# Repacking the four heads' attention scores into three PSUM banks and running the suffix sums as split float32r matmuls

A Trainium2 kernel in raw Bass, reviewed for correctness before it was run.

## The reference

~~~python
import jax, jax.numpy as jnp
from jax import lax
import numpy as np
D_MODEL = 2048
BATCH = 1
SEQ = 256
DEPTH = 2
N_A_LAYERS = DEPTH // 2
N_B_LAYERS = DEPTH - N_A_LAYERS
POOL_WINDOWS = (2, 4, 8, 16)
N_POOL_GROUPS = len(POOL_WINDOWS)
POOL_GROUP_DIM = D_MODEL // N_POOL_GROUPS
HEAD_DIM = 128
N_HEADS = D_MODEL // HEAD_DIM
Q_BLOCK = 128
N_GROUPS = 4
EXPERTS_PER_GROUP = 4
N_EXPERTS = N_GROUPS * EXPERTS_PER_GROUP
TOP_K_IN_GROUP = 2
D_FF_EXPERT = D_MODEL // 4
EPS = 1e-6
kernel_name = "hybrid_pool_stickbreak_hmoe"
def rmsnorm(x, g):
    xf = x.astype(jnp.float32)
    y = xf * lax.rsqrt(jnp.mean(xf * xf, axis=-1, keepdims=True) + EPS)
    return (y * g.astype(jnp.float32)).astype(x.dtype)
def pool_mixer(x, pool_w, pool_scale):
    B, S, D = x.shape
    xf = x.reshape(B, S, N_POOL_GROUPS, POOL_GROUP_DIM).astype(jnp.float32)
    csum = jnp.cumsum(xf, axis=1)
    pos = jnp.arange(S)
    outs = []
    for gi, w in enumerate(POOL_WINDOWS):
        c = csum[:, :, gi]
        c_prev = jnp.pad(c, ((0, 0), (w, 0), (0, 0)))[:, :S]
        cnt = jnp.minimum(pos + 1, w).astype(jnp.float32)[None, :, None]
        outs.append((c - c_prev) / cnt - xf[:, :, gi])
    pooled = jnp.stack(outs, axis=2).astype(x.dtype)
    y = jnp.einsum("bsgc,gcd->bsgd", pooled, pool_w).reshape(B, S, D)
    return y * pool_scale
def head_rms(x, g):
    xf = x.astype(jnp.float32)
    y = xf * lax.rsqrt(jnp.mean(xf * xf, axis=-1, keepdims=True) + EPS)
    return (y * g.astype(jnp.float32)).astype(x.dtype)
def shared_kv(h, kv_norm, w_kv, k_norm):
    B, S, D = h.shape
    kv = rmsnorm(h, kv_norm) @ w_kv
    k, v = jnp.split(kv, 2, axis=-1)
    k = head_rms(k.reshape(B, S, N_HEADS, HEAD_DIM), k_norm)
    v = v.reshape(B, S, N_HEADS, HEAD_DIM)
    return k.transpose(0, 2, 1, 3), v.transpose(0, 2, 1, 3)
def stick_breaking(q, k, v):
    S = q.shape[2]
    scale = HEAD_DIM ** -0.5
    outs = []
    for b0 in range(0, S, Q_BLOCK):
        n_k = b0 + Q_BLOCK
        qb = q[:, :, b0:n_k]
        kb = k[:, :, :n_k]
        vb = v[:, :, :n_k]
        z = jnp.einsum("bhqd,bhkd->bhqk", qb, kb).astype(jnp.float32) * scale
        t_pos = b0 + jnp.arange(Q_BLOCK)
        s_pos = jnp.arange(n_k)
        causal = s_pos[None, :] < t_pos[:, None]
        log_keep = jnp.where(causal, jax.nn.log_sigmoid(-z), 0.0)
        after = lax.cumsum(log_keep, axis=3, reverse=True) - log_keep
        a = jnp.where(causal, jnp.exp(jax.nn.log_sigmoid(z) + after), 0.0)
        outs.append(jnp.einsum("bhqk,bhkd->bhqd", a.astype(vb.dtype), vb))
    return jnp.concatenate(outs, axis=2)
def stick_breaking_layer(x, k, v, w_q, q_norm, w_o):
    B, S, D = x.shape
    q = head_rms((x @ w_q).reshape(B, S, N_HEADS, HEAD_DIM), q_norm)
    o = stick_breaking(q.transpose(0, 2, 1, 3), k, v)
    return o.transpose(0, 2, 1, 3).reshape(B, S, D) @ w_o
def hier_moe(x, w_grp, b_grp, w_rt, b_rt, w_gate, w_up, w_down):
    B, S, D = x.shape
    T = B * S
    xt = x.reshape(T, D)
    grp_logits = (xt @ w_grp + b_grp).astype(jnp.float32)
    grp_prob = jax.nn.softmax(grp_logits, axis=-1)
    g_idx = jnp.argmax(grp_logits, axis=-1)
    g_w = jnp.take_along_axis(grp_prob, g_idx[:, None], axis=-1)
    exp_logits = (jnp.einsum("td,gde->tge", xt, w_rt) + b_rt).astype(jnp.float32)
    sel = jnp.take_along_axis(exp_logits, g_idx[:, None, None], axis=1)[:, 0]
    top_v, top_i = lax.top_k(sel, TOP_K_IN_GROUP)
    top_w = jax.nn.softmax(top_v, axis=-1) * g_w
    within = jnp.sum(jax.nn.one_hot(top_i, EXPERTS_PER_GROUP, dtype=jnp.float32)
                     * top_w[..., None], axis=1)
    gate = (jax.nn.one_hot(g_idx, N_GROUPS, dtype=jnp.float32)[:, :, None]
            * within[:, None, :]).reshape(T, N_EXPERTS).astype(x.dtype)
    h = jax.nn.silu(jnp.einsum("td,edf->tef", xt, w_gate)) * jnp.einsum("td,edf->tef", xt, w_up)
    y = jnp.einsum("tef,efd->td", h * gate[:, :, None], w_down)
    return y.reshape(B, S, D)
def setup_inputs(seed: int = 0) -> dict:
    key = jax.random.key(seed)
    ks = jax.random.split(key, 20)
    f32 = jnp.float32
    D, C, HD, F = D_MODEL, POOL_GROUP_DIM, HEAD_DIM, D_FF_EXPERT
    def nrm(k, shape, fan_in):
        return jax.random.normal(k, shape, f32) * fan_in ** -0.5
    def gain(k, shape):
        return 1.0 + 0.05 * jax.random.normal(k, shape, f32)
    return {
        "x": jax.random.normal(ks[0], (BATCH, SEQ, D), f32),
        "norm_mix": gain(ks[1], (DEPTH, D)),
        "norm_ffn": gain(ks[2], (DEPTH, D)),
        "pool_w": nrm(ks[3], (N_A_LAYERS, N_POOL_GROUPS, C, C), C),
        "pool_scale": gain(ks[4], (N_A_LAYERS, D)),
        "kv_norm": gain(ks[5], (D,)),
        "w_kv": nrm(ks[6], (D, 2 * D), D),
        "k_norm": gain(ks[7], (HD,)),
        "w_q": nrm(ks[8], (N_B_LAYERS, D, D), D),
        "q_norm": gain(ks[9], (N_B_LAYERS, HD)),
        "w_o": nrm(ks[10], (N_B_LAYERS, D, D), D),
        "moe_w_grp": nrm(ks[11], (DEPTH, D, N_GROUPS), D),
        "moe_b_grp": 0.01 * jax.random.normal(ks[12], (DEPTH, N_GROUPS), f32),
        "moe_w_rt": nrm(ks[13], (DEPTH, N_GROUPS, D, EXPERTS_PER_GROUP), D),
        "moe_b_rt": 0.01 * jax.random.normal(ks[14], (DEPTH, N_GROUPS, EXPERTS_PER_GROUP), f32),
        "moe_w_gate": nrm(ks[15], (DEPTH, N_EXPERTS, D, F), D),
        "moe_w_up": nrm(ks[16], (DEPTH, N_EXPERTS, D, F), D),
        "moe_w_down": nrm(ks[17], (DEPTH, N_EXPERTS, F, D), F),
    }
def reference(x, norm_mix, norm_ffn, pool_w, pool_scale, kv_norm, w_kv, k_norm,
              w_q, q_norm, w_o, moe_w_grp, moe_b_grp, moe_w_rt, moe_b_rt,
              moe_w_gate, moe_w_up, moe_w_down):
    h = x
    k = v = None
    for i in range(DEPTH):
        if i < N_A_LAYERS:
            h = h + pool_mixer(rmsnorm(h, norm_mix[i]), pool_w[i], pool_scale[i])
        else:
            j = i - N_A_LAYERS
            if j == 0:
                k, v = shared_kv(h, kv_norm, w_kv, k_norm)
            h = h + stick_breaking_layer(rmsnorm(h, norm_mix[i]), k, v,
                                         w_q[j], q_norm[j], w_o[j])
        h = h + hier_moe(rmsnorm(h, norm_ffn[i]), moe_w_grp[i], moe_b_grp[i],
                         moe_w_rt[i], moe_b_rt[i], moe_w_gate[i], moe_w_up[i],
                         moe_w_down[i])
    return h
_drawn_inputs = setup_inputs
def setup_inputs(seed=0):
    import zlib
    import numpy as np
    out = dict(_drawn_inputs(seed))
    spreads = {}
    factors = {'k_norm': 3.891, 'q_norm': 3.918, 'moe_b_grp': 5.177, 'moe_b_rt': 4.401}
    for name, (base, spread) in spreads.items():
        noise = np.random.default_rng([zlib.crc32(name.encode()), seed]).standard_normal(out[name].shape)
        drawn = base * np.exp(spread * noise) if base else spread * noise
        out[name] = __import__('jax').numpy.asarray(drawn.astype(out[name].dtype))
    for name, factor in factors.items():
        out[name] = (out[name] * factor).astype(out[name].dtype)
    return out
~~~

## The kernel before

This version passed the check below.

Parts that the change does not touch are left out, as marked.

~~~python
from contextlib import ExitStack
import numpy as np
import concourse.bass as bass
from concourse import mybir
F32 = mybir.dt.float32
BF16 = mybir.dt.bfloat16
I32 = mybir.dt.int32
ALU = mybir.AluOpType
ACT = mybir.ActivationFunctionType
AX_X = mybir.AxisListType.X
P = 128
SEQ = 256
D = 2048
NT = SEQ // P
KD = D // P
NG = 4
GD = D // NG
WINDOWS = (2, 4, 8, 16)
HD = 128
NH = D // HD
HG = NH // NG
EXP = 16
EPG = EXP // NG
FF = 512
KF = FF // P
CAP = 64
NPAIR = EXP // 2
NBLK = 4
BLK = D // NBLK
SLOTS = 12
PAIR_SLOTS = 2 * SLOTS
EXTRA = 5
EARLY = 2
WIDE = SLOTS + EXTRA
PEELED = 3
AHEAD = PEELED * PAIR_SLOTS
FIRST = WIDE + EARLY
EARLY_LOADS = (6, 7)
ROUND = [m for m in range(FIRST) if m not in EARLY_LOADS]
BEFORE = {m: m - WIDE if m - FIRST >= WIDE else ROUND[m - FIRST] for m in range(FIRST, AHEAD)}
# ... lines 41 to 44 left out
PLACES = {m: place_of(m) for m in range(AHEAD)}
EXTRA_USES = [sum(1 for m in range(AHEAD) if PLACES[m] == ("extra", j)) for j in range(EXTRA)] + [1] * EARLY
def use_of(m):
    return 1 + use_of(BEFORE[m]) if m in BEFORE else 0
OLD_XR = 18
ISSUE_ORDER = [[0, 1, 2, 3, 4, 5, 8, 9, 10, 11, 12, *EARLY_LOADS, 13, 14, 15, 16, 17, OLD_XR],
               [OLD_XR, 0, 1, 2, 3, 4, 5, 8, 9, 10, 11, 12, *EARLY_LOADS, 13, 14, 15, 16, 17]]
MOE_SLOTS = NPAIR * PAIR_SLOTS - sum(EXTRA_USES)
UNIT_BUFS = 3
EPS = 1e-6
BIG = 1e30
F32R = mybir.dt.float32r
ZC = SEQ + P
C_ID, C_TRI, C_IOTA = 0, 128, 256
C_TIE = C_IOTA + CAP
C_STACK = C_TIE + 16
C_EARLY = C_STACK + 20
C_NSUF, C_NONE, C_ADD = C_EARLY, C_EARLY + 128, C_EARLY + 256
C_END = C_ADD + ZC
REACH = 16
BAND = P + REACH + P
V_MIX, V_Q, V_KV, V_FFN, V_HEAD, V_END = 0, 16, 32, 48, 80, 82
def constant_table():
    c = np.zeros((P, C_END), np.float32)
    row, col = np.arange(P)[:, None], np.arange(P)[None, :]
    c[:, C_ID:C_ID + P] = row == col
    c[:, C_TRI:C_TRI + P] = row < col
    c[:, C_NSUF:C_NSUF + P] = -(row >= col).astype(np.float32)
    c[:, C_NONE:C_NONE + P] = -1.0
# ... lines 74 to 83 left out
        m = ((src <= dst) & (src > dst - w)) / np.minimum(dst + 1, w) - (src == dst)
        out[:, g, :P + REACH], out[:, g, P + REACH:] = m[:P, :P + REACH], m[P:, P:]
    return out.reshape(P, NG * BAND)
def build(nc, x, norm_mix, norm_ffn, pool_w, pool_scale, kv_norm, w_kv, k_norm, w_q, q_norm, w_o,
          w_grp, b_grp, w_rt, b_rt, w_gate, w_up, w_down, table, bands, out):
    with ExitStack() as ctx:
        def sb(name, shape, dt=F32):
            return ctx.enter_context(nc.sbuf_tensor(name, shape, dt))
        def sem(name):
            return ctx.enter_context(nc.semaphore(name))
        ring = sb("ring", [P, SLOTS, 2048])
        resid = sb("resid", [P, NT, D])
        const = sb("const", [P, C_END])
        vecs = sb("vecs", [P, V_END])
        ffn_gain = sb("ffn_gain", [P, 2, KD])
        bias = sb("bias", [P, 2, 20])
        w_route = sb("w_route", [P, 2 * KD * 20 + 12])
        ssq_part = sb("ssq_part", [P, NT, NBLK])
        ssq = sb("ssq", [P, NT])
        rs = sb("rs", [P, NT])
        rs_rest = sb("rs_rest", [P, NT])
        rs_parts = sb("rs_parts", [P, NT, 3], BF16)
        slot_scale = sb("slot_scale", [CAP, 2, 2])
        half = sb("half", [P, NT * HG])
        head_ssq = sb("head_ssq", [P, NT, HG])
        head_rs = sb("head_rs", [P, NT, HG])
# ... lines 110 to 114 left out
        KB = 1024
        ARENA = -(-nc.sbuf_base // 32) * 32
        sb("arena", [P, 102 * KB // 4])
        def at(offset, name, shape, dt=F32):
            return nc.alloc_sbuf_tensor_at(name, shape, dt, offset=ARENA + offset)
        xs = at(0, "xs", [P, 2, KD, SEQ], F32R)
# ... lines 121 to 131 left out
        scale_3 = at(90 * KB, "scale_3", [P, BLK])
        scale_rows = [scale_012[:, 0, :], scale_012[:, 1, :], scale_012[:, 2, :], scale_3[:, :]]
        xr = at(56 * KB, "xr", [P, 8, SEQ])
        xr_all = at(56 * KB, "xr_all", [P, KD, SEQ])
        parts = at(72 * KB, "parts", [P, 3, NT, D], BF16)
        rest = at(96 * KB, "rest", [P, NT, BLK])
        junk = at(100 * KB, "junk", [P, BLK], BF16)
        oT = at(56 * KB, "oT", [P, NH, SEQ])
        kT = at(72 * KB, "kT", [P, HG, SEQ])
        qT = at(76 * KB, "qT", [P, HG, SEQ])
        vrow = at(80 * KB, "vrow", [P, NT, HG * HD])
        raw = at(84 * KB, "raw", [P, NT, HG, HD])
        lnk = at(88 * KB, "lnk", [P, HG, ZC])
        soft = at(94 * KB, "soft", [P, HG, ZC])
        att = soft
        squares = at(100 * KB, "squares", [P, HG, HD])
        junk_att = at(88 * KB, "junk_att", [P, D])
        y_hi = at(0, "y_hi", [P, NBLK, BLK], F32R)
        xg = at(8 * KB, "xg", [P, 2, KD, CAP])
        silu_g = at(16 * KB, "silu_g", [CAP, FF])
        hid = at(18 * KB, "hid", [CAP, FF])
        hidT = at(20 * KB, "hidT", [P, 2, KF, CAP])
        pick = at(31 * KB, "pick", [P, NT, 2, CAP], BF16)
        logitsT = at(24 * KB, "logitsT", [P, SEQ])
        putT = at(25 * KB, "putT", [P, SEQ], F32R)
        lg = at(26 * KB, "lg", [P, NT, 20])
# ... lines 158 to 184 left out
        ps = ctx.enter_context(nc.psum_tensor("ps", [P, 8, 512], F32))
# ... lines 186 to 189 left out
        FIRST_SCALES = ps[0:CAP, 5, 506:512]
# ... lines 191 to 247 left out
                for l in range(2)]
        proj_out = sem("proj_out")
        sq_done = sem("sq_done")
        head_sums = sem("head_sums")
        head_rs_done = sem("head_rs_done")
        head_normed = sem("head_normed")
        heads_turned = sem("heads_turned")
        heads_out = sem("heads_out")
        z_done = sem("z_done")
        act_step = sem("act_step")
        ln_done = sem("ln_done")
        soft_done = sem("soft_done")
        cum_done = sem("cum_done")
        shift_done = sem("shift_done")
        att_done = sem("att_done")
        o_done = sem("o_done")
        o_out = sem("o_out")
        stored = sem("stored")
        START_MOE = [NG, NG + MOE_SLOTS + NG * SLOTS + NBLK * 4]
        START_ATT = START_MOE[0] + MOE_SLOTS
        START_O = START_ATT + NG * SLOTS
        UNIT_ATT = 2 * NG
        UNIT_O = UNIT_ATT + 2 * NG * SLOTS
        ADD_BASE = [8, 16 + 8 * NPAIR]
        ADD_O = 8 + 8 * NPAIR
        TURN_ROUTE = [8, 24]
        TURN_ATT = 16
        TILE0_ATT = NG
        TILE0_O = NG + 3 * NG
        SSQ = [2, 2 + 8, 2 + 8 + 2, 2 + 8 + 2 + 8]
        TABLES = 16 * 6
        ROUTES = 16 * 6
        VECS, IDENT, W_ROUTE, GAINS, BIASES = 1, 2, 4, 5, 6
# ... lines 281 to 286 left out
        RING_OF = {}
        EXTRA_OF = {}
# ... lines 289 to 294 left out
        LOAD_OF = {r: m for m, r in RING_OF.items()}
# ... lines 296 to 307 left out
        WIDE_FROM = 4
# ... lines 309 to 327 left out
        WARM_START, WARM_BANDS, WARM_ROUTE, WARM_PICK, WARM_UNITS = 56, 16, 16, 6, 4
        BAND_BANKS = (0, 1, 2, 3, 0, 1, 6, 7)
        TURN_AT = 11
        WS_EXTRA = 3
        EXTRA_BUFS = [extra[:, j, :] for j in (1, 2, 0, 3, 4)] + [early[j][:, :] for j in range(EARLY)]
        LAST_UNITS = (UNIT_ATT, UNIT_O + 8 * NBLK)
        XS_HALF_READ = (4, UNIT_O + 8 * (NBLK - 1) + 4)
        def last_use(l, b):
            return max(u for u in range(LAST_UNITS[l]) if u % UNIT_BUFS == b) + 1
        MIX_BANKS = (4, 2)
        PUT_BANKS = ((4, 5), (2, 3), (4, 5), (6, 7))
        X_BANKS = (2, 3, 0, 1, 2, 3, 6, 7)
        LAST_DOWN = (16, 20)
        HALF = BLK // 2
        LAST = EXP - 1
        def last_y_ps(c, h):
            return ps[CAP * h:CAP * h + CAP, 1, 0:HALF] if c % 2 == 0 else ps[CAP * h:CAP * h + CAP, 0, HALF:2 * HALF]
        def in_tiles(s, t, c):
            half = parts[:, s, t, c // 2 * 1024:(c // 2 + 1) * 1024].rearrange("q (j p) -> q j p", j=8)
            return half[:, :, 64 * (c % 2):64 * (c % 2) + 64]
        def rest_tiles(t):
            return rest[:, t].rearrange("q (j p) -> q j p", j=8)
        def resid_tiles(t, c):
            return resid[:, t, c * BLK:(c + 1) * BLK].rearrange("q (p j) -> q j p", j=8)
        def resid_top(t, c):
            return resid[:, t, c * BLK:(c + 1) * BLK].bitcast(BF16).rearrange("q (p j h) -> q j p h", j=8, h=2)[:, :, :, 1]
        def rest_top(t):
            return rest[:, t].bitcast(BF16).rearrange("q (j p h) -> q j p h", j=8, h=2)[:, :, :, 1]
        block = ctx.enter_context(nc.Block())
        @block.sync
        def _(sp):
            def load(n, src, dst=None, i=0, per=0):
                if n >= SLOTS:
                    before, value = when_read(n - SLOTS)
                    sp.wait_ge(before, value + i * per * (2 if before is unit_lo else 1))
                sp.dma_start(four(n) if dst is None else dst, src).then_inc(slot_loaded[n % SLOTS], 16)
            def expert_load(l, e, m):
                if m < 8:
# ... lines 366 to 376 left out
            def moe(l):
                n0 = START_MOE[l]
                for m in ISSUE_ORDER[l] + list(range(FIRST, AHEAD)):
                    e, part = m // SLOTS, m % SLOTS
                    if m in EXTRA_OF:
# ... lines 382 to 395 left out
                        sp.dma_start(row.rearrange("p (k c) -> p k c", k=4) if part < 8 else row,
                                     expert_load(l, e, part)).then_inc(extra_loaded[j], 16)
                    else:
                        n = n0 + RING_OF[m]
# ... lines 400 to 443 left out
            sp.dma_start(vec_rows[V_MIX:V_Q + KD, :], norm_mix.rearrange("l (k p) -> (l k) p", p=P)).then_inc(table_loaded, 16)
            sp.dma_start(const[:, 0:C_EARLY], table[:, 0:C_EARLY]).then_inc(table_loaded, 16)
            sp.dma_start(vec_rows[V_KV:V_KV + KD, :], kv_norm.rearrange("(k p) -> k p", p=P)).then_inc(table_loaded, 16)
            sp.dma_start(vec_rows[V_FFN:V_FFN + 2 * KD, :], norm_ffn.rearrange("l (k p) -> (l k) p", p=P)).then_inc(table_loaded, 16)
# ... lines 448 to 465 left out
            group(0, START_ATT, 0)
            sp.dma_start(const[:, C_EARLY:C_END], table[:, C_EARLY:C_END]).then_inc(late_loaded, 16)
            with sp.Fori(1, NG) as g:
                group(g, START_ATT + SLOTS, g - 1)
# ... lines 470 to 531 left out
        def _(act):
# ... lines 533 to 569 left out
            def second(l, c, t):
                act.wait_ge(rest_done[t], NBLK * l + c + 1)
                nc.scalar.activation(in_tiles(1, t, c), rest_top(t), ACT.Copy).then_inc(mid_done[t], 1)
            def moe(l, between=None):
                n0 = NPAIR * PAIR_SLOTS * l
# ... lines 575 to 579 left out
                def expert_in(i, b):
# ... lines 581 to 585 left out
                    nc.scalar.activation(hidT[:, b], ps[:, 1 - b, 0:KF * CAP].rearrange("p (k s) -> p k s", k=KF),
                                         ACT.Copy).then_inc(hidT_done, 1)
                def y_out(b, c, y):
                    h = c % 2
                    nc.scalar.activation(y[CAP * b:CAP * b + CAP, c, :], ps[CAP * h:CAP * h + CAP, 2 + c // 2, :],
                                         ACT.Copy).then_inc(y_hi_done, 1)
                def pair(i):
                    for b in range(2):
                        expert_in(i, b)
                        if b == 0:
                            nc.scalar.activation(putT[:, :], ps[:, 1, SEQ:2 * SEQ], ACT.Copy).then_inc(putT_done, 1)
                        act.wait_ge(slot_read, n0 + SLOTS * (2 * i + b + 1))
                        for c in range(NBLK):
# ... lines 599 to 601 left out
                def last_pairs(between=None):
                    pair(NPAIR - 2)
                    for b in range(2):
# ... lines 605 to 609 left out
                        nc.scalar.activation(hidT[:, b], ps[:, 0, 0:KF * CAP].rearrange("p (k s) -> p k s", k=KF),
                                             ACT.Copy).then_inc(hidT_done, 1)
                        if b == 0:
                            nc.scalar.activation(last_putT[:, :], ps[:, 0, SEQ:2 * SEQ], ACT.Copy).then_inc(putT_done, 1)
                    act.wait_ge(slot_read, n0 + SLOTS * (LAST - 1) + LAST_DOWN[1])
                    for c in range(NBLK):
                        y_out(0, c, last_y_hi)
                    def last_y(c):
                        act.wait_ge(slot_read, n0 + SLOTS * LAST + 8 + c + 1)
                        for h in range(2):
                            nc.scalar.activation(last_y_hi[CAP:2 * CAP, c, h * HALF:(h + 1) * HALF],
                                                 last_y_ps(c, h), ACT.Copy).then_inc(y_hi_done, 1)
                    for c in range(NBLK):
                        last_y(c)
                    if between is not None:
                        between()
                    act.wait_ge(mix_done, 8 * NPAIR * (l + 1) - 1)
                    nc.scalar.activation(resid[:, 0, 3 * BLK:], ps[:, PUT_BANKS[3][0], :], ACT.Copy).then_inc(row0_added, 1)
                act.wait_ge(route_dve, 3 * (l + 1))
                count = act.value_load(flags[0:1, l:l + 1], min_val=0, max_val=SEQ)
                with act.If(count > CAP):
                    last_pairs()
                    with act.Fori(0, EXP) as e:
                        for t in range(NT):
# ... lines 634 to 637 left out
                            nc.scalar.activation(o_hidT[:, :, :], ps[:, 2, :].rearrange("p (k s) -> p k s", k=KF),
                                                 ACT.Copy).then_inc(over[l]["hidT"], 1)
                    act.wait_ge(over[l]["added"], 4 * NT * EXP)
                    if between is not None:
# ... lines 642 to 703 left out
            def projected(g, kind):
                for t in range(NT):
                    if t == 0:
                        act.wait_ge(tile0_done, TILE0_ATT + 3 * g + kind + 1)
                    else:
                        act.wait_ge(unit_used, UNIT_ATT + 24 * g + 8 * kind + 8)
                    dst = vrow[:, t, :] if kind == 2 else raw[:, t].rearrange("p h d -> p (h d)")
                    nc.scalar.activation(dst, ps[:, 4 + t, :], ACT.Copy, scale=rs[:, t:t + 1]).then_inc(proj_out, 1)
            def heads(g, kind):
                for t in range(NT):
                    act.wait_ge(heads_turned, 4 * g + 2 * kind + t + 1)
                    nc.scalar.activation((kT, qT)[kind][:, :, t * P:(t + 1) * P],
                                         ps[:, 6 + t, :].rearrange("p (h q) -> p h q", h=HG),
                                         ACT.Copy, scale=vecs[:, V_HEAD + kind:V_HEAD + kind + 1]).then_inc(heads_out, 1)
            def exp_terms(g):
                act.wait_ge(z_done, g + 1)
                nc.scalar.activation(lnk[:, :, :], ps[:, 0:HG, 0:ZC], ACT.Abs).then_inc(act_step, 1)
                act.wait_ge(act_step, 2 * g + 1)
                nc.scalar.activation(lnk[:, :, :], lnk[:, :, :], ACT.Exp, scale=-1.0).then_inc(act_step, 1)
            def log_terms(g):
                act.wait_ge(act_step, 2 * g + 2)
                nc.scalar.activation(lnk[:, :, :], lnk[:, :, :], ACT.Ln, bias=1.0).then_inc(ln_done, 1)
            def weights(g):
                act.wait_ge(shift_done, g + 1)
                nc.scalar.activation(att[:, :, :], lnk[:, :, :], ACT.Exp).then_inc(att_done, 1)
            def square_rows(t):
                act.wait_ge(ssq_done, SSQ[1] + t)
                nc.scalar.activation(junk_att[:, :], resid[:, t, :], ACT.Square,
                                     accum_out=ssq[:, t:t + 1]).then_inc(ssq_done, 1)
            def group(g, i, first=False, last=False):
                G = g + i
                def units(*js):
                    for j in js:
                        att_unit(g, j, True, i)
                if first:
                    square_rows(0)
                else:
                    units(2)
                    exp_terms(G - 1)
                    units(3)
                    log_terms(G - 1)
                units(4, 5)
                if first:
                    square_rows(1)
                units(6, 7, 8, 9)
                if first:
                    act.wait_ge(rs_done, 3)
                projected(G, 0)
                units(10, 11)
                if not first:
                    weights(G - 1)
                units(12, 13)
                heads(G, 0)
                units(14, 15, 16, 17)
                projected(G, 1)
                units(18, 19, 20, 21)
                heads(G, 1)
# ... lines 761 to 769 left out
            def turned_hi(b):
                act.wait_ge(turned, TURN_ATT + b + 1)
                nc.scalar.activation(xs[:, 0, 2 * b:2 * b + 2, :],
                                     ps[:, X_BANKS[b], :].rearrange("p (k t) -> p k t", k=2),
                                     ACT.Copy).then_inc(xs_hi, 1)
            def lead_in():
                att_unit(0, 0)
# ... lines 777 to 792 left out
            def o_chunk(c):
                if c == 0:
                    act.wait_ge(unit_used, UNIT_O)
                if c < 3:
                    act.wait_ge(o_out, 2 * c + 2)
                    nc.scalar.activation(xs[:, 0, 4 * c:4 * c + 4, :], oT[:, 4 * c:4 * c + 4, :],
                                         ACT.Copy).then_inc(xs_hi, 1)
                else:
                    for b in range(2):
                        act.wait_ge(o_done, 2 * c + b + 1)
                        nc.scalar.activation(xs[:, 0, 12 + 2 * b:14 + 2 * b, :].rearrange("p h t -> p (h t)"), ps[:, 6 + b, :],
                                             ACT.Copy).then_inc(xs_hi, 1)
            o_chunk(0)
            o_chunk(1)
# ... lines 807 to 842 left out
        def _(dve):
# ... lines 844 to 850 left out
            def unit(u, n, h, gain=None, i=0, per_u=0):
# ... lines 852 to 854 left out
                if gain is None:
                    nc.vector.tensor_tensor(ws[:, b, 1], src, ws[:, b, 0].bitcast(F32), ALU.subtract).then_inc(unit_lo, 1)
                else:
                    for k in range(2):
# ... lines 859 to 862 left out
            def left(l, c, t):
# ... lines 864 to 867 left out
                nc.vector.tensor_tensor(rest_tiles(t), resid_tiles(t, c), resid_top(t, c),
                                        ALU.subtract).then_inc(rest_done[t], 1)
            def third(l, c):
                dve.wait_ge(rest_done[0], NBLK * l + c + 1)
                nc.vector.tensor_tensor(in_tiles(2, 0, c), rest_tiles(0), rest_top(0),
                                        ALU.subtract).then_inc(lo_done[0], 1)
            def router_rows(l, c):
                dve.wait_ge(turned, TURN_ROUTE[l] + 2 * c + 2)
                nc.vector.tensor_copy(xr[:, 4 * (c % 2) + 2:4 * (c % 2) + 4, :],
                                      ps[:, turn_bank(l, c) + 1, :].rearrange("p (k t) -> p k t", k=2)).then_inc(xr_dve, 1)
            def mean_square(n, whole):
                dve.wait_ge(ssq_done, SSQ[n])
                if not whole:
                    step(nc.vector.tensor_reduce(ssq[:, :], ssq_part[:, :, :], AX_X, ALU.add))
                nc.vector.tensor_scalar(ssq[:, :], ssq[:, :], 1.0 / D, EPS, ALU.mult, ALU.add).then_inc(ms_done, 1)
            def moe(l, between=None):
                n0 = NPAIR * PAIR_SLOTS * l
# ... lines 885 to 893 left out
                LOGITS = lg_ps.rearrange("p t (r e) -> p t r e", r=5)
                ROWS = lg[:, :, :].rearrange("p t (r e) -> p (t r) e", r=5)
                ROWS_PS = lg_ps.rearrange("p t (r e) -> p (t r) e", r=5)
# ... lines 897 to 899 left out
                GROUP = group_hot[:, :, :]
# ... lines 901 to 1064 left out
                with dve.If(most_count > CAP):
# ... lines 1066 to 1068 left out
                    for n in range(4 * NT):
                        t, k = n // 4, 4 * (n % 4)
                        dve.wait_ge(over[l]["rows"], n + 1)
                        nc.vector.tensor_tensor(xr_all[:, k:k + 4, t * P:(t + 1) * P],
                                                ps[:, n, :].rearrange("p (k s) -> p k s", k=4),
                                                per_feature(ffn_gain[:, l, k:k + 4], 4, P),
                                                ALU.mult).then_inc(over[l]["xr"], 1)
                    with dve.Fori(0, EXP) as e:
                        for t in range(NT):
                            dve.wait_ge(over[l]["silu"], NT * e + t + 1)
                            nc.vector.scalar_tensor_tensor(out=o_hid[:, :], in0=ps[:, 1, :], scalar=rs[:, t:t + 1],
                                                           in1=o_silu[:, :], op0=ALU.mult,
                                                           op1=ALU.mult).then_inc(over[l]["hid"], 1)
                            dve.wait_ge(over[l]["down"], NT * e + t + 1)
                            for c in range(NBLK):
                                rb = resid[:, t, c * BLK:(c + 1) * BLK]
                                nc.vector.scalar_tensor_tensor(
                                    out=rb, in0=ps[:, 4 + c, :], scalar=over_gate[:, t, bass.ds(e, 1)],
                                    in1=rb, op0=ALU.mult, op1=ALU.add).then_inc(over[l]["added"], 1)
                            dve.wait_ge(over[l]["added"], 4 * NT * e + 4 * t + 4)
                    if between is not None:
# ... lines 1090 to 1109 left out
            def route_weights():
                dve.wait_ge(vec_turned, 2)
                for l in range(2):
                    nc.vector.tensor_tensor(
                        w_route[:, 320 * l:320 * l + 320].rearrange("p (k r e) -> p k r e", r=5, e=4),
                        ps[:, 6 + l, 0:320].rearrange("p (e r k) -> p k r e", e=4, r=5),
                        vecs[:, V_FFN + KD * l:V_FFN + KD * l + KD].unsqueeze(2).unsqueeze(3).to_broadcast([P, KD, 5, 4]),
                        ALU.mult).then_inc(vec_done, 1)
                nc.vector.tensor_copy(ffn_gain[:, :, :].rearrange("p l (h j) -> p l h j", j=8),
                                      ps[:, 6, 320:352].rearrange("p (j l h) -> p l h j", j=8, l=2)).then_inc(vec_done, 1)
                nc.vector.tensor_copy(bias[:, :, :].rearrange("p l e -> p (l e)"), ps[:, 7, 320:360]).then_inc(vec_done, 1)
            def mixed_in(g, t):
# ... lines 1122 to 1126 left out
                mixed = ps[:, MIX_BANKS[g % 2] + t, :]
                nc.vector.tensor_tensor(mixed, mixed, scale_rows[g], ALU.mult).then_inc(mixed_done, 1)
                rb = resid[:, t, g * BLK:(g + 1) * BLK]
                dve.wait_ge(mixed_done, 2 * g + t + 1)
                nc.vector.tensor_tensor(rb, rb, mixed, ALU.add).then_inc(resid_added, 1)
            mean_square(0, True)
            dve.wait_ge(rs_done, 1)
# ... lines 1134 to 1186 left out
            def head_squares(g, kind):
                for t in range(NT):
                    dve.wait_ge(proj_out, 6 * g + 2 * kind + t + 1)
                    nc.vector.tensor_tensor(squares[:, :, :], raw[:, t], raw[:, t], ALU.mult).then_inc(sq_done, 1)
                    dve.wait_ge(sq_done, 8 * g + 4 * kind + 2 * t + 1)
                    nc.vector.tensor_reduce(head_ssq[:, t, :], squares[:, :, :], AX_X, ALU.add).then_inc(sq_done, 1)
                    dve.wait_ge(sq_done, 8 * g + 4 * kind + 2 * t + 2)
                nc.vector.tensor_scalar(head_ssq[:, :, :], head_ssq[:, :, :], 1.0 / HD, EPS,
                                        ALU.mult, ALU.add).then_inc(head_sums, 1)
            def head_scale(g, kind):
                dve.wait_ge(head_rs_done, 2 * g + kind + 1)
                nc.vector.tensor_tensor(raw[:, :, :, :], raw[:, :, :, :],
                                        head_rs[:, :, :].unsqueeze(3).to_broadcast([P, NT, HG, HD]),
                                        ALU.mult).then_inc(head_normed, 1)
            def softplus(g):
                dve.wait_ge(ln_done, g + 1)
                nc.vector.scalar_tensor_tensor(out=soft[:, :, :], in0=ps[:, 0:HG, 0:ZC], scalar=0.0, in1=lnk[:, :, :],
                                               op0=ALU.max, op1=ALU.add).then_inc(soft_done, 1)
            def masked(g):
                dve.wait_ge(late_loaded, 16)
                dve.wait_ge(soft_done, 2 * g + 1)
                nc.vector.scalar_tensor_tensor(out=soft[:, :, :],
                                               in0=const[:, C_ADD:C_ADD + ZC].unsqueeze(1).to_broadcast([P, HG, ZC]),
                                               scalar=0.0, in1=soft[:, :, :], op0=ALU.is_ge,
                                               op1=ALU.mult).then_inc(soft_done, 1)
            def shift(g):
                dve.wait_ge(cum_done, g + 1)
                nc.vector.tensor_tensor(lnk[:, :, :], ps[:, 0:HG, 0:ZC],
                                        const[:, C_ADD:C_ADD + ZC].unsqueeze(1).to_broadcast([P, HG, ZC]),
                                        ALU.add).then_inc(shift_done, 1)
            def outputs(g):
                for b in range(2):
                    dve.wait_ge(o_done, 2 * g + b + 1)
                    nc.vector.tensor_copy(oT[:, bass.ds(HG * g + 2 * b, 2), :],
                                          ps[:, 6 + b, :].rearrange("p (h q) -> p h q", h=2)).then_inc(o_out, 1)
            def group(g, i, first=False, last=False):
                G = g + i
                def units(*js):
                    for j in js:
                        att_unit(g, j, i)
                if not first:
                    units(2, 3)
                    softplus(G - 1)
                units(4, 5)
                if first:
                    mean_square(2, True)
                else:
                    masked(G - 1)
                units(6, 7, 8, 9)
                head_squares(G, 0)
                units(10)
                head_scale(G, 0)
                units(11)
                if not first:
                    shift(G - 1)
                units(12, 13, 14, 15, 16, 17)
                if not first:
                    outputs(G - 1)
                head_squares(G, 1)
                units(18)
                head_scale(G, 1)
# ... lines 1248 to 1255 left out
            def turned_lo(b):
                dve.wait_ge(xs_hi, 8 + b + 1)
                nc.vector.tensor_tensor(xs[:, 1, 2 * b:2 * b + 2, :],
                                        ps[:, X_BANKS[b], :].rearrange("p (k t) -> p k t", k=2),
                                        xs[:, 0, 2 * b:2 * b + 2, :].bitcast(F32), ALU.subtract).then_inc(xs_lo, 1)
            def lead_in():
                att_unit(0, 0)
# ... lines 1263 to 1278 left out
            def o_chunk(c):
                if c < 3:
                    dve.wait_ge(xs_hi, 16 + c + 1)
                    nc.vector.tensor_tensor(xs[:, 1, 4 * c:4 * c + 4, :], oT[:, 4 * c:4 * c + 4, :],
                                            xs[:, 0, 4 * c:4 * c + 4, :].bitcast(F32), ALU.subtract).then_inc(xs_lo, 1)
                else:
                    for b in range(2):
                        k = 12 + 2 * b
                        dve.wait_ge(xs_hi, 16 + c + b + 1)
                        nc.vector.tensor_tensor(xs[:, 1, k:k + 2, :].rearrange("p h t -> p (h t)"), ps[:, 6 + b, :],
                                                xs[:, 0, k:k + 2, :].rearrange("p h t -> p (h t)").bitcast(F32),
                                                ALU.subtract).then_inc(xs_lo, 1)
            o_chunk(0)
            o_chunk(1)
# ... lines 1293 to 1303 left out
            for c in range(NBLK):
# ... lines 1305 to 1307 left out
                for t in range(NT):
# ... lines 1309 to 1312 left out
                    rb = resid[:, t, c * BLK:(c + 1) * BLK]
                    nc.vector.tensor_tensor(rb, rb, ps[:, 4 + t, :], ALU.add).then_inc(resid_added, 1)
                if c + 1 < NBLK:
                    o_unit(8 * c + 10)
# ... lines 1317 to 1330 left out
        def _(pe):
            mm = nc.tensor.matmul
            def unit(u, tiles, first, last_unit, free=None, i=0, per_u=0, bank=4):
                pe.wait_ge(unit_lo, u + 1 + i * per_u)
                b = u % UNIT_BUFS
# ... lines 1336 to 1364 left out
            def route_block(l, c):
# ... lines 1366 to 1375 left out
                if c == NBLK - 1:
                    last.then_inc(route_mm, 1)
            def keep_clock(n, bank=3):
                for _ in range(n):
                    for c in (0, P):
                        mm(ps[:, bank, c:c + P], counters[:, 1, :], counters[:, 1, :], start=True, stop=True)
            def moe(l, between=None):
# ... lines 1383 to 1423 left out
                PICKS = NPAIR * l
                XG = EXP * l
# ... lines 1426 to 1689 left out
            pe.wait_ge(table_loaded, TABLES)
            nc.tensor.transpose(ps[:, 4, 0:V_END], vec_rows[0:V_END, :], const[0:V_END, C_ID:C_ID + V_END]).then_inc(vec_turned, 1)
            for t in range(NT):
                pe.wait_ge(x_loaded[t], 16)
# ... lines 1694 to 1726 left out
            moe(0, lambda: turn_pair(0))
            def att_unit(g, j, i=0, first=False):
                kind = j // 8
                def evacuated(t):
# ... lines 1731 to 1733 left out
                    pe.wait_ge(xs_lo, 8 + j + 1)
                unit(UNIT_ATT + 24 * g + j, (2 * (j % 8), 2 * (j % 8) + 1), j % 8 == 0, j % 8 == 7, evacuated, i, 24)
            TURN_BESIDE = ((1, 2, 3), (4, 5), (6, 7), (), (), (), (), ())
            def turn_heads(g, kind):
                pe.wait_ge(head_normed, 2 * g + kind + 1)
                for t in range(NT):
                    for h in range(HG):
                        last = nc.tensor.transpose(ps[:, 6 + t, h * P:(h + 1) * P], raw[:, t, h, :], ident)
                    last.then_inc(heads_turned, 1)
            def scores(g):
                pe.wait_ge(heads_out, 4 * g + 4)
                for h in range(HG):
                    mm(ps[:, h, 0:SEQ], kT[:, h, 0:P], qT[:, h, :], start=True, stop=False, skip_group_check=True)
                    last = mm(ps[:, h, SEQ:ZC], kT[:, h, P:SEQ], qT[:, h, P:SEQ], start=False, stop=True,
                              skip_group_check=True)
                last.then_inc(z_done, 1)
            def suffix_sums(g):
                pe.wait_ge(late_loaded, 16)
                pe.wait_ge(soft_done, 2 * g + 2)
                for h in range(HG):
                    mm(ps[:, h, 0:ZC], const[:, C_NSUF:C_NSUF + P], soft[:, h, :], start=False, stop=False,
                       skip_group_check=True)
                    last = mm(ps[:, h, P:SEQ], const[:, C_NONE:C_NONE + P], soft[:, h, SEQ:ZC], start=False, stop=True,
                              skip_group_check=True)
                last.then_inc(cum_done, 1)
            def mix_values(g):
                pe.wait_ge(att_done, g + 1)
                for h in range(HG):
                    c = (h % 2) * SEQ
                    mm(ps[:, 6 + h // 2, c:c + SEQ], vrow[:, 0, h * P:(h + 1) * P], att[:, h, 0:SEQ], start=True,
                       stop=False)
                    last = mm(ps[:, 6 + h // 2, c + P:c + SEQ], vrow[:, 1, h * P:(h + 1) * P], att[:, h, SEQ:ZC],
                              start=False, stop=True)
                    if h % 2:
                        last.then_inc(o_done, 1)
            def group(g, i, first):
                G = g + i
                if not first:
                    scores(G - 1)
                for j in range(8):
                    if first:
                        for b in TURN_BESIDE[j]:
                            turn_pair(b)
                        if j == 0:
# ... lines 1778 to 1801 left out
            def o_unit(j):
                def free(t):
                    if j == 0:
                        pe.wait_ge(proj_out, 6 * NG - 1 + t)
                    else:
                        pe.wait_ge(resid_added, ADD_O + 2 * (j // 8 - 1) + t + 1)
                if j < 8 and j % 2 == 0 or j == 7:
                    pe.wait_ge(xs_lo, 16 + j // 2 + 1 + j % 2)
                unit(UNIT_O + j, (2 * (j % 8), 2 * (j % 8) + 1), j % 8 == 0, j % 8 == 7, free)
            scores(NG - 1)
            for j in range(4):
                o_unit(j)
            suffix_sums(NG - 1)
            o_unit(4)
            o_unit(5)
            pe.wait_ge(heads_out, 4 * NG)
            pe.wait_ge(proj_out, 6 * NG)
            mix_values(NG - 1)
            o_unit(6)
            o_unit(7)
            for c in range(1, NBLK):
                for j in range(4):
                    o_unit(8 * c + j)
                if c == 1:
                    pe.wait_ge(shift_done, NG)
                turn_block(1, c - 1)
                for j in range(4, 8):
                    o_unit(8 * c + j)
                route_block(1, c - 1)
            turn_block(1, NBLK - 1)
            moe(1)
_INS = ["x", "norm_mix", "norm_ffn", "pool_w", "pool_scale", "kv_norm", "w_kv", "k_norm", "w_q", "q_norm", "w_o",
        "moe_w_grp", "moe_b_grp", "moe_w_rt", "moe_b_rt", "moe_w_gate", "moe_w_up", "moe_w_down"]
def kernel(**inputs):
    import concourse.bacc as bacc
    from concourse.bass_utils import run_bass_kernel_spmd
    nc = bacc.Bacc("TRN2", target_bir_lowering=False, num_devices=1, dynamic_dma_scratch_size=1024)
    arrays, args = {}, []
    tables = {"constant_table": constant_table(), "band_table": band_table()}
    for name in [*_INS, *tables]:
        a = tables[name] if name in tables else np.ascontiguousarray(inputs[name])
        arrays[f"in_{name}"] = a
        args.append(nc.dram_tensor(f"in_{name}", a.shape, mybir.dt.from_np(a.dtype), kind="ExternalInput").ap())
    out = nc.dram_tensor("out_rows", (1, SEQ, D), F32, kind="ExternalOutput").ap()
# ... lines 1846 to 1849 left out
~~~

## The change

The change packs the causal score blocks of a head group densely: two heads' first-key blocks in each of banks 0 and 1, and all four last-key blocks in bank 2. ScalarE and VectorE then process 3 x 512 contiguous columns. The suffix sums of the softplus terms, formerly slow float32 matmuls, become float32r matmuls over a rounded part and an exact remainder, with the 0/-1 weights rounded in place once. The last group keeps the float32 path, because the rounding steps run only inside the group loop.

~~~diff
--- before.py
+++ after.py
@@ -57,9 +57,9 @@
 ZC = SEQ + P
 C_ID, C_TRI, C_IOTA = 0, 128, 256
 C_TIE = C_IOTA + CAP
 C_STACK = C_TIE + 16
-C_EARLY = C_STACK + 20
+C_EARLY = C_STACK + 24
 C_NSUF, C_NONE, C_ADD = C_EARLY, C_EARLY + 128, C_EARLY + 256
 C_END = C_ADD + ZC
 REACH = 16
 BAND = P + REACH + P
@@ -92,9 +92,11 @@
         def sem(name):
             return ctx.enter_context(nc.semaphore(name))
         ring = sb("ring", [P, SLOTS, 2048])
         resid = sb("resid", [P, NT, D])
+        CONST = nc.sbuf_base
         const = sb("const", [P, C_END])
+        suffix_r = nc.alloc_sbuf_tensor_at("suffix_r", [P, 2, P], F32R, offset=CONST + 4 * C_NSUF)
         vecs = sb("vecs", [P, V_END])
         ffn_gain = sb("ffn_gain", [P, 2, KD])
         bias = sb("bias", [P, 2, 20])
         w_route = sb("w_route", [P, 2 * KD * 20 + 12])
@@ -140,10 +142,12 @@
         kT = at(72 * KB, "kT", [P, HG, SEQ])
         qT = at(76 * KB, "qT", [P, HG, SEQ])
         vrow = at(80 * KB, "vrow", [P, NT, HG * HD])
         raw = at(84 * KB, "raw", [P, NT, HG, HD])
-        lnk = at(88 * KB, "lnk", [P, HG, ZC])
-        soft = at(94 * KB, "soft", [P, HG, ZC])
+        lnk = at(88 * KB, "lnk", [P, 3, 4 * P])
+        soft = at(94 * KB, "soft", [P, 3, 4 * P])
+        soft_hi = at(88 * KB, "soft_hi", [P, 3, 4 * P], F32R)
+        soft_lo = at(94 * KB, "soft_lo", [P, 3, 4 * P], F32R)
         att = soft
         squares = at(100 * KB, "squares", [P, HG, HD])
         junk_att = at(88 * KB, "junk_att", [P, D])
         y_hi = at(0, "y_hi", [P, NBLK, BLK], F32R)
@@ -256,8 +260,11 @@
         z_done = sem("z_done")
         act_step = sem("act_step")
         ln_done = sem("ln_done")
         soft_done = sem("soft_done")
+        suffix_done = sem("suffix_done")
+        soft_hi_done = sem("soft_hi_done")
+        soft_lo_done = sem("soft_lo_done")
         cum_done = sem("cum_done")
         shift_done = sem("shift_done")
         att_done = sem("att_done")
         o_done = sem("o_done")
@@ -341,8 +348,16 @@
         HALF = BLK // 2
         LAST = EXP - 1
         def last_y_ps(c, h):
             return ps[CAP * h:CAP * h + CAP, 1, 0:HALF] if c % 2 == 0 else ps[CAP * h:CAP * h + CAP, 0, HALF:2 * HALF]
+        def first_keys(z, h):
+            return z[:, h // 2, (h % 2) * SEQ:(h % 2) * SEQ + SEQ]
+        def last_keys(z, h):
+            return z[:, 2, h * P:h * P + P]
+        def all_first_keys(z):
+            return z[:, 0:2, :].rearrange("p b (h c) -> p (b h) c", h=2)
+        def all_last_keys(z):
+            return z[:, 2, :].rearrange("p (h c) -> p h c", h=HG)
         def in_tiles(s, t, c):
             half = parts[:, s, t, c // 2 * 1024:(c // 2 + 1) * 1024].rearrange("q (j p) -> q j p", j=8)
             return half[:, :, 64 * (c % 2):64 * (c % 2) + 64]
         def rest_tiles(t):
@@ -716,16 +731,19 @@
                                          ps[:, 6 + t, :].rearrange("p (h q) -> p h q", h=HG),
                                          ACT.Copy, scale=vecs[:, V_HEAD + kind:V_HEAD + kind + 1]).then_inc(heads_out, 1)
             def exp_terms(g):
                 act.wait_ge(z_done, g + 1)
-                nc.scalar.activation(lnk[:, :, :], ps[:, 0:HG, 0:ZC], ACT.Abs).then_inc(act_step, 1)
+                nc.scalar.activation(lnk[:, :, :], ps[:, 0:3, :], ACT.Abs).then_inc(act_step, 1)
                 act.wait_ge(act_step, 2 * g + 1)
                 nc.scalar.activation(lnk[:, :, :], lnk[:, :, :], ACT.Exp, scale=-1.0).then_inc(act_step, 1)
             def log_terms(g):
                 act.wait_ge(act_step, 2 * g + 2)
                 nc.scalar.activation(lnk[:, :, :], lnk[:, :, :], ACT.Ln, bias=1.0).then_inc(ln_done, 1)
+            def rounded(g):
+                act.wait_ge(soft_done, 3 * g + 3)
+                nc.scalar.activation(soft_hi[:, :, :], soft[:, :, :], ACT.Copy).then_inc(soft_hi_done, 1)
             def weights(g):
-                act.wait_ge(shift_done, g + 1)
+                act.wait_ge(shift_done, 2 * g + 2)
                 nc.scalar.activation(att[:, :, :], lnk[:, :, :], ACT.Exp).then_inc(att_done, 1)
             def square_rows(t):
                 act.wait_ge(ssq_done, SSQ[1] + t)
                 nc.scalar.activation(junk_att[:, :], resid[:, t, :], ACT.Square,
@@ -744,9 +762,15 @@
                     log_terms(G - 1)
                 units(4, 5)
                 if first:
                     square_rows(1)
-                units(6, 7, 8, 9)
+                    act.wait_ge(late_loaded, 16)
+                    nc.scalar.activation(suffix_r[:, :, :], const[:, C_NSUF:C_NSUF + 2 * P].rearrange("p (a c) -> p a c", a=2),
+                                         ACT.Copy).then_inc(suffix_done, 1)
+                units(6)
+                if not first:
+                    rounded(G - 1)
+                units(7, 8, 9)
                 if first:
                     act.wait_ge(rs_done, 3)
                 projected(G, 0)
                 units(10, 11)
@@ -1199,21 +1223,28 @@
                                         head_rs[:, :, :].unsqueeze(3).to_broadcast([P, NT, HG, HD]),
                                         ALU.mult).then_inc(head_normed, 1)
             def softplus(g):
                 dve.wait_ge(ln_done, g + 1)
-                nc.vector.scalar_tensor_tensor(out=soft[:, :, :], in0=ps[:, 0:HG, 0:ZC], scalar=0.0, in1=lnk[:, :, :],
+                nc.vector.scalar_tensor_tensor(out=soft[:, :, :], in0=ps[:, 0:3, :], scalar=0.0, in1=lnk[:, :, :],
                                                op0=ALU.max, op1=ALU.add).then_inc(soft_done, 1)
             def masked(g):
                 dve.wait_ge(late_loaded, 16)
-                dve.wait_ge(soft_done, 2 * g + 1)
-                nc.vector.scalar_tensor_tensor(out=soft[:, :, :],
-                                               in0=const[:, C_ADD:C_ADD + ZC].unsqueeze(1).to_broadcast([P, HG, ZC]),
-                                               scalar=0.0, in1=soft[:, :, :], op0=ALU.is_ge,
-                                               op1=ALU.mult).then_inc(soft_done, 1)
+                dve.wait_ge(soft_done, 3 * g + 1)
+                seen = const[:, C_ADD:C_ADD + P].unsqueeze(1).to_broadcast([P, HG, P])
+                for part in (all_first_keys(soft)[:, :, 0:P], all_last_keys(soft)):
+                    nc.vector.scalar_tensor_tensor(out=part, in0=seen, scalar=0.0, in1=part, op0=ALU.is_ge,
+                                                   op1=ALU.mult).then_inc(soft_done, 1)
+            def remainder(g):
+                dve.wait_ge(soft_hi_done, g + 1)
+                nc.vector.tensor_tensor(soft_lo[:, :, :], soft[:, :, :], soft_hi[:, :, :].bitcast(F32),
+                                        ALU.subtract).then_inc(soft_lo_done, 1)
             def shift(g):
                 dve.wait_ge(cum_done, g + 1)
-                nc.vector.tensor_tensor(lnk[:, :, :], ps[:, 0:HG, 0:ZC],
-                                        const[:, C_ADD:C_ADD + ZC].unsqueeze(1).to_broadcast([P, HG, ZC]),
+                nc.vector.tensor_tensor(all_first_keys(lnk), all_first_keys(ps),
+                                        const[:, C_ADD:C_ADD + SEQ].unsqueeze(1).to_broadcast([P, HG, SEQ]),
+                                        ALU.add).then_inc(shift_done, 1)
+                nc.vector.tensor_tensor(all_last_keys(lnk), all_last_keys(ps),
+                                        const[:, C_ADD:C_ADD + P].unsqueeze(1).to_broadcast([P, HG, P]),
                                         ALU.add).then_inc(shift_done, 1)
             def outputs(g):
                 for b in range(2):
                     dve.wait_ge(o_done, 2 * g + b + 1)
@@ -1231,9 +1262,12 @@
                 if first:
                     mean_square(2, True)
                 else:
                     masked(G - 1)
-                units(6, 7, 8, 9)
+                units(6, 7)
+                if not first:
+                    remainder(G - 1)
+                units(8, 9)
                 head_squares(G, 0)
                 units(10)
                 head_scale(G, 0)
                 units(11)
@@ -1742,28 +1776,36 @@
                     last.then_inc(heads_turned, 1)
             def scores(g):
                 pe.wait_ge(heads_out, 4 * g + 4)
                 for h in range(HG):
-                    mm(ps[:, h, 0:SEQ], kT[:, h, 0:P], qT[:, h, :], start=True, stop=False, skip_group_check=True)
-                    last = mm(ps[:, h, SEQ:ZC], kT[:, h, P:SEQ], qT[:, h, P:SEQ], start=False, stop=True,
+                    mm(first_keys(ps, h), kT[:, h, 0:P], qT[:, h, :], start=(h % 2 == 0), stop=False, skip_group_check=True)
+                    last = mm(last_keys(ps, h), kT[:, h, P:SEQ], qT[:, h, P:SEQ], start=(h == 0), stop=False,
                               skip_group_check=True)
                 last.then_inc(z_done, 1)
-            def suffix_sums(g):
-                pe.wait_ge(late_loaded, 16)
-                pe.wait_ge(soft_done, 2 * g + 2)
-                for h in range(HG):
-                    mm(ps[:, h, 0:ZC], const[:, C_NSUF:C_NSUF + P], soft[:, h, :], start=False, stop=False,
-                       skip_group_check=True)
-                    last = mm(ps[:, h, P:SEQ], const[:, C_NONE:C_NONE + P], soft[:, h, SEQ:ZC], start=False, stop=True,
-                              skip_group_check=True)
+            def suffix_sums(g, split=True):
+                if split:
+                    pe.wait_ge(suffix_done, 1)
+                    pe.wait_ge(soft_lo_done, g + 1)
+                else:
+                    pe.wait_ge(soft_done, 3 * g + 3)
+                parts_of = (soft_hi, soft_lo) if split else (soft,)
+                weights_of = suffix_r if split else suffix_r[:, :, :].bitcast(F32)
+                for bank in range(3):
+                    for part in parts_of:
+                        mm(ps[:, bank, :], weights_of[:, 0, :], part[:, bank, :], start=False, stop=False, skip_group_check=True)
+                for bank in range(2):
+                    for part in parts_of:
+                        last = mm(ps[:, bank, :].rearrange("p (h c) -> p h c", h=2)[:, :, P:SEQ], weights_of[:, 1, :],
+                                  part[:, 2, bank * SEQ:bank * SEQ + SEQ], start=False, stop=part is parts_of[-1],
+                                  skip_group_check=True)
                 last.then_inc(cum_done, 1)
             def mix_values(g):
                 pe.wait_ge(att_done, g + 1)
                 for h in range(HG):
                     c = (h % 2) * SEQ
-                    mm(ps[:, 6 + h // 2, c:c + SEQ], vrow[:, 0, h * P:(h + 1) * P], att[:, h, 0:SEQ], start=True,
+                    mm(ps[:, 6 + h // 2, c:c + SEQ], vrow[:, 0, h * P:(h + 1) * P], first_keys(att, h), start=True,
                        stop=False)
-                    last = mm(ps[:, 6 + h // 2, c + P:c + SEQ], vrow[:, 1, h * P:(h + 1) * P], att[:, h, SEQ:ZC],
+                    last = mm(ps[:, 6 + h // 2, c + P:c + SEQ], vrow[:, 1, h * P:(h + 1) * P], last_keys(att, h),
                               start=False, stop=True)
                     if h % 2:
                         last.then_inc(o_done, 1)
             def group(g, i, first):
@@ -1810,9 +1852,9 @@
                 unit(UNIT_O + j, (2 * (j % 8), 2 * (j % 8) + 1), j % 8 == 0, j % 8 == 7, free)
             scores(NG - 1)
             for j in range(4):
                 o_unit(j)
-            suffix_sums(NG - 1)
+            suffix_sums(NG - 1, split=False)
             o_unit(4)
             o_unit(5)
             pe.wait_ge(heads_out, 4 * NG)
             pe.wait_ge(proj_out, 6 * NG)
@@ -1822,9 +1864,9 @@
             for c in range(1, NBLK):
                 for j in range(4):
                     o_unit(8 * c + j)
                 if c == 1:
-                    pe.wait_ge(shift_done, NG)
+                    pe.wait_ge(shift_done, 2 * NG)
                 turn_block(1, c - 1)
                 for j in range(4, 8):
                     o_unit(8 * c + j)
                 route_block(1, c - 1)
~~~

## The check

The check is the build for the chip, then a run in the instruction-level simulator with its race detector on. The run must end, and the outputs must be finite and agree with the reference within bounds. The ways it can end:

A. it passes
B. a data race: two accesses to the same memory (SBUF, PSUM or DRAM) that nothing orders, a PSUM bank conflict among them
C. a semaphore race: a wait that different increments can meet, or an increment or clear that is not ordered with a wait and can change what the wait sees
D. deadlock or hang: instructions wait on each other for ever, whether the build finds the cycle, the simulator stops, or the run times out
E. NaN or inf turns up in an output or on the way
F. wrong values: finite, but they differ from the reference by more than the check allows
G. a read of memory that was never written or still holds another tile's data, or an access out of bounds
H. the build refuses the kernel: no space, an operand or instruction that the hardware rules do not allow, or a check of the builder such as low-precision accumulation
I. the chip stops the program with an error

## The review, before the run

**PSUM layout and written-bits.** `first_keys(ps, h)` uses `start=(h % 2 == 0)`, so heads 0 and 2 clear banks 0 and 1. Heads 1 and 3 find columns 256:512 with clear bits and overwrite. `last_keys` uses `start=(h == 0)`, which clears bank 2 once, and the other three heads take disjoint 128-column slices. The Trainium skill's PSUM page gives exactly this idiom: one clearing matmul per bank, with later groups on disjoint columns. All 3 x 512 columns are written before `ps[:, 0:3, :]` is read, and every column's bit is set before the suffix matmuls accumulate.

**Bank reuse.** `scores(G)` overwrites what `shift(G-1)` read. PE has already passed `att_done` in `mix_values(G-1)`, and `att_done` follows `shift_done`. In the tail, `turn_block` waits for `2 * NG` = 8, which matches two increments in each of four groups.

**Aliased buffers.** `soft_hi` lies on `lnk` and `soft_lo` lies on `soft`.
- `rounded` overwrites `lnk` only after `soft_done` reaches 3g+3, so `softplus` has finished reading it.
- `remainder` waits for `soft_hi_done` and subtracts in place.
- PE waits for `soft_lo_done`, which implies that both halves are ready.
- `shift` overwrites `lnk` only after `cum_done`, so PE has finished with `soft_hi`.
- `weights` overwrites `soft` after both shifts.
- The next `softplus` follows `outputs`, which waits for `o_done`.

No unordered pair is left.

**Counts.** `soft_done` rises by one in `softplus` and two in `masked`. The waits are 3g+1, 3g+3 and, in the tail, 12. `soft_hi_done` and `soft_lo_done` reach 3 over groups 0 to 2, and the split path asks for at most 3. The tail uses `split=False` and needs neither. All increments of each semaphore come from one engine.

**Constants.** `C_NSUF` is now 360, so its byte offset 1440 is 45 x 32. `CONST` follows `ring` (98304 bytes) and `resid` (16384 bytes), both multiples of 32. `const` grows from 3984 to 4000 bytes, the same after rounding to 32. The in-place write to `suffix_r` waits for `late_loaded`. PE waits for `suffix_done` in the first split call, and the later float32 call inherits that order.

**Deadlock.** ACT now waits for `late_loaded` in the first group. SP issues that load after twelve ring loads, whose slots were last used by MoE layer 0. None of them waits for an attention unit, so no cycle forms.

The tighter question is where PE calls `suffix_sums(G-1)` inside `group`, which is not shown. `remainder` now follows DVE unit 7. With `UNIT_BUFS = 3`, unit 7 needs PE to have consumed unit 4, so the call must come after at least five units. Before, after three was enough. `shift` sits after unit 11, which suggests PE makes the call near unit 8.

**Masks and shapes.** Only the two diagonal blocks are masked, and the off-diagonal block (keys 0 to 127, queries 128 to 255) is always causal. Using the first 128 columns of `C_ADD` for the last keys is right if both diagonal blocks of that table are equal, as strict causality implies. `all_first_keys` merges strides 512 and 256 into four steps of 256, in head order. `mix_values` indexes `att` with the same helpers.

The second suffix loop gives `mm` a [P, 2, 128] output against a [P, 256] moving operand. The element counts and order agree: head 2·bank, then head 2·bank+1.

**Group flags.** Scores now end with `stop=False`, and bank 2 never gets a stop. Every matmul involved passes `skip_group_check=True`, and stop has no effect on the data.

**Numerics.** The weights 0 and -1 are exact in float32r. High part plus remainder keeps close to float32 accuracy, the same scheme the projections use. A large z still cancels against its own softplus.

**Least trust:** the hidden position of PE's `suffix_sums` call against the later `remainder`, then the open groups and the builder's view of the 3-D output.

Chances: A 0.77, B 0.04, C 0.01, D 0.05, E 0.02, F 0.04, G 0.01, H 0.05, I 0.01

Forecast: A

## The result

The version passed the check. It also gave the right result on a Trainium2 chip.

## An earlier try

An earlier version of this change gave wrong values:

~~~text
output 0 (1, 256, 2048): relative error 6.377e-01 (under 2e-2 is asked for); farthest at (0, 252, 1334): 4.288625717163086 for -2.5445055961608887
~~~

From that version to this one:

~~~diff
--- before.py
+++ after.py
@@ -1771,20 +1771,20 @@
             def turn_heads(g, kind):
                 pe.wait_ge(head_normed, 2 * g + kind + 1)
                 for t in range(NT):
                     for h in range(HG):
                         last = nc.tensor.transpose(ps[:, 6 + t, h * P:(h + 1) * P], raw[:, t, h, :], ident)
                     last.then_inc(heads_turned, 1)
             def scores(g):
                 pe.wait_ge(heads_out, 4 * g + 4)
                 for h in range(HG):
-                    mm(first_keys(ps, h), kT[:, h, 0:P], qT[:, h, :], start=True, stop=False, skip_group_check=True)
-                    last = mm(last_keys(ps, h), kT[:, h, P:SEQ], qT[:, h, P:SEQ], start=True, stop=False,
+                    mm(first_keys(ps, h), kT[:, h, 0:P], qT[:, h, :], start=(h % 2 == 0), stop=False, skip_group_check=True)
+                    last = mm(last_keys(ps, h), kT[:, h, P:SEQ], qT[:, h, P:SEQ], start=(h == 0), stop=False,
                               skip_group_check=True)
                 last.then_inc(z_done, 1)
             def suffix_sums(g, split=True):
                 if split:
                     pe.wait_ge(suffix_done, 1)
                     pe.wait_ge(soft_lo_done, g + 1)
                 else:
                     pe.wait_ge(soft_done, 3 * g + 3)
                 parts_of = (soft_hi, soft_lo) if split else (soft,)
~~~

## Which parts matter

Each of these was run through the same check:

- the change without its part at lines 1235 to 1757 (from `units(6, 7, 8, 9)`) of the kernel before: was refused by the build ("AssertionError: matmul output free dimension mismatch: expected 512 (rhs free dimension), but got 384 /   line 1361, in build: @block.tensor /   line 1831, in _: group(1, g - 1, False)")

## Why

**Written-bits.** The earlier try decides this one. Its only difference is `start=True` on every matmul in `scores`, and it gave a relative error of 6.377e-01.

The Trainium skill's PSUM page says that a starting matmul clears the written-bits, not the data, of its whole 2 KiB bank on every quadrant it writes. With two heads in a bank, head 1 therefore cleared head 0's bits in bank 0, and head 3 cleared head 2's in bank 1. In bank 2 only head 3's columns 384:512 kept theirs.

The scores themselves stayed readable, so `exp_terms` and `softplus` still saw the right numbers. The loss came in `suffix_sums`, whose `start=False` matmul overwrites where a bit is clear. Seven of the twelve 128-column blocks lost z: the first keys of heads 0 and 2 (two blocks each) and the last keys of heads 0, 1 and 2. `shift` then read a suffix sum alone. The values were finite and wrong, with no error raised.

The passing lines are `start=(h % 2 == 0)` and `start=(h == 0)`. One matmul clears each bank, and the other heads find clear bits in disjoint columns, overwrite and set them. All 1536 columns are set before the first suffix matmul adds.

**Counts.** `masked` now increments `soft_done` twice after `softplus` once, hence `3 * g + 1` and `3 * g + 3`. `shift` increments twice, hence `act.wait_ge(shift_done, 2 * g + 2)` and `pe.wait_ge(shift_done, 2 * NG)`. If `weights` had kept `g + 1`, group 0 would pass after the first-key add, and ACT could read `lnk[:, 2, :]` before DVE had written it (not run). If the tail had kept `NG`, the wait would be met at group 1's second add (not run).

**Reused buffers.** `soft_hi` lies on `lnk` and `soft_lo` on `soft`. `rounded` waits for 3g+3, which comes after `softplus` has read `lnk`. `remainder` waits for `soft_hi_done` and works in place, element by element. PE waits for `soft_lo_done`, which implies both halves. `shift` rewrites `lnk` only after `cum_done`, when PE has finished with `soft_hi`.

The final group passes `split=False`, reads `soft` directly and waits for `3 * g + 3` = 12. Its use of `suffix_r` is ordered because PE already passed `suffix_done` in group 0's split call.

**Layout.** `scores`, `masked`, `shift` and `mix_values` use `first_keys`, `last_keys`, `all_first_keys` and `all_last_keys`. `suffix_sums` indexes the banks directly, and its `part[:, 2, bank * SEQ:bank * SEQ + SEQ]` takes heads 2·bank and 2·bank+1 in the same order, so the head order agrees. The run without the part from line 1235 to 1757 was refused with "expected 512 (rhs free dimension), but got 384". This fits the old `soft[:, h, :]`, now 512 wide, against `ps[:, h, 0:ZC]`. It shows that the packing and the matmuls must change together, and nothing about ordering.

**Aliased constants.** `suffix_r` sits at `CONST + 4 * C_NSUF`, and `C_NSUF` is now 360, so the byte offset is 1440, a multiple of 32; with the old 356 it was 1424, which is not. Whether the build needs this alignment is not shown.

**Numerics.** The weights are 0 and -1, and in every group but the last `soft` is fed as a rounded part plus a remainder. The passing result shows that this is accurate enough. Whether `soft_hi` alone would be is not run.

**Not settled.** The place of the `suffix_sums(G - 1)` call inside `group` is left out, so only the completed run shows that the later `remainder` leaves no cycle. None of the runs tests a single wait in isolation.

## On a chip

This version also gave the right result on a Trainium2 chip, so the main question a simulator pass leaves open is answered for that run. The PSUM page says trn2 keeps written-bits per quadrant and column, not per element; the outputs in `scores` and `suffix_sums` span all 128 partitions, so by the code that difference does not arise. Whether the repacking is faster is shown by nothing here.

## The review in hindsight

The forecast was right. The deciding step was the first paragraph, which took `start=(h % 2 == 0)` and `start=(h == 0)`, applied the rule that a start clears the whole bank, and confirmed that "every column's bit is set before the suffix matmuls accumulate". That is exactly where the earlier try went wrong.

The count check was also sound: two increments of `shift_done` in each of four groups against `2 * NG`, and three of `soft_done` against 3g+3. The alias list gave an order for each overwrite it named; it left out `exp_terms`, which rewrites `lnk` for the next group.

The review put its least trust in the position of PE's `suffix_sums` call. That was fair, since the line is left out; its bound of at least five units is a correct deduction from `UNIT_BUFS = 3`, and the completed run closed it.

One step was firmer than its support. "None of them waits for an attention unit, so no cycle forms" rests on the body of SP's `group`, which is not printed. The run bears the conclusion out, but the printed code alone does not prove it.

## What to carry to other kernels

When several accumulation groups are open at once in one PSUM bank and share 32-partition quadrants, let only the first matmul issued there start, check that it writes every 32-partition quadrant that the others write, and check that the groups use disjoint columns. Reading the bank before the next accumulation will not reveal an extra start on columns disjoint from the earlier groups': such a start clears the bits and not the data of the other columns, so their loss appears only when a later non-starting matmul overwrites instead of adding. When a packed layout changes a tile's shape, change every matmul that takes it in the same step, or the build may refuse the operands.
